# A change to a kernel

A Trainium2 kernel in Tile. Each change is traced through the code before it is run; then its result is given, and at the end why.

## The inputs

From the reference program:

~~~python
D_MODEL = 1024
BATCH = 1
SEQ = 2048
DEPTH = 1
DEC_BATCH = 8
DEC_SEQ = 8
PAST_LEN = 8192
PAGE_SIZE = 128
HEAD_DIM = 64
ATT_HEADS = 8
ATT_W = ATT_HEADS * HEAD_DIM
RWKV_HEADS = 8
RWKV_W = RWKV_HEADS * HEAD_DIM
MIX_W = ATT_W + RWKV_W
DIL_BRANCHES = ((128, 1), (512, 4), (2048, 16))
MAX_WINDOW = 2048
ROT_DIM = HEAD_DIM // 4
ROPE_THETA = 500000.0
DECAY_LORA = 64
AAA_LORA = 64
GATE_LORA = 128
RWKV_IN = 3 * RWKV_W + DECAY_LORA + AAA_LORA + GATE_LORA
IN_W = 3 * ATT_W + RWKV_IN
D_FF = 4 * D_MODEL
NORM_EPS = 1e-6
LNX_EPS = 64e-5
kernel_name = 'hybrid_dilated_attn_rwkv7_step'
_drawn_inputs = setup_inputs
def setup_inputs(seed: int = 0) -> dict:
    key = jax.random.key(seed)
    ks = jax.random.split(key, 32)
    f32 = jnp.float32
    nrm = lambda kk, shape, s: jax.random.normal(kk, shape, f32) * s
    WB = min(MAX_WINDOW, PAST_LEN)
    return {
        'x_prompt': nrm(ks[0], (BATCH, SEQ, D_MODEL), 1.0),
        'x_sample': nrm(ks[1], (DEC_BATCH, DEC_SEQ, D_MODEL), 1.0),
        'cache_k': nrm(ks[2], (DEPTH, DEC_BATCH, WB, ATT_HEADS, HEAD_DIM), 1.0),
        'cache_v': nrm(ks[3], (DEPTH, DEC_BATCH, WB, ATT_HEADS, HEAD_DIM), 1.0),
        'state_wkv': nrm(ks[4], (DEPTH, DEC_BATCH, RWKV_HEADS, HEAD_DIM, HEAD_DIM), 0.3),
        'state_shift': nrm(ks[5], (DEPTH, DEC_BATCH, RWKV_IN), 1.0),
        'c_prompt': nrm(ks[6], (BATCH, D_MODEL), 1.0),
        'c_sample': nrm(ks[7], (DEC_BATCH, D_MODEL), 1.0),
        'norm1_g': 1.0 + nrm(ks[8], (DEPTH, D_MODEL), 0.05),
        'norm2_g': 1.0 + nrm(ks[9], (DEPTH, D_MODEL), 0.05),
        'w_ada': nrm(ks[10], (DEPTH, D_MODEL, 6 * D_MODEL), 0.5 * D_MODEL ** -0.5),
        'b_ada': nrm(ks[11], (DEPTH, 6 * D_MODEL), 0.02),
        'w_in': nrm(ks[12], (DEPTH, D_MODEL, IN_W), D_MODEL ** -0.5),
        'w_out': nrm(ks[13], (DEPTH, MIX_W, D_MODEL), MIX_W ** -0.5),
        'mu': jax.random.uniform(ks[14], (DEPTH, RWKV_IN), f32),
        'w0': jax.random.uniform(ks[15], (DEPTH, RWKV_W), f32, -4.0, 1.0),
        'w2': nrm(ks[16], (DEPTH, DECAY_LORA, RWKV_W), 0.5 * DECAY_LORA ** -0.5),
        'a0': nrm(ks[17], (DEPTH, RWKV_W), 0.5),
        'a2': nrm(ks[18], (DEPTH, AAA_LORA, RWKV_W), 0.5 * AAA_LORA ** -0.5),
        'g2': nrm(ks[19], (DEPTH, GATE_LORA, RWKV_W), GATE_LORA ** -0.5),
        'k_k': 0.85 + nrm(ks[20], (DEPTH, RWKV_W), 0.1),
        'k_a': 1.0 + nrm(ks[21], (DEPTH, RWKV_W), 0.1),
        'r_k': nrm(ks[22], (DEPTH, RWKV_HEADS, HEAD_DIM), 0.1),
        'lnx_g': 1.0 + nrm(ks[23], (DEPTH, RWKV_W), 0.05),
        'lnx_b': nrm(ks[24], (DEPTH, RWKV_W), 0.02),
        'w_ff1': nrm(ks[25], (DEPTH, D_MODEL, D_FF), D_MODEL ** -0.5),
        'w_ff2': nrm(ks[26], (DEPTH, D_FF, D_MODEL), D_FF ** -0.5),
        'normf_g': 1.0 + nrm(ks[27], (D_MODEL,), 0.05),
    }
def setup_inputs(seed=0):
    import zlib
    import numpy as np
    out = dict(_drawn_inputs(seed))
    spreads = {}
    factors = {'cache_k': 3.057, 'lnx_g': 8.0, 'lnx_b': 34.024, 'norm2_g': 3.293}
    for name, (base, spread) in spreads.items():
        noise = np.random.default_rng([zlib.crc32(name.encode()), seed]).standard_normal(out[name].shape)
        drawn = base * np.exp(spread * noise) if base else spread * noise
        out[name] = __import__('jax').numpy.asarray(drawn.astype(out[name].dtype))
    for name, factor in factors.items():
        out[name] = (out[name] * factor).astype(out[name].dtype)
    return out
~~~

## The kernel

This version passes the check below. Parts that the changes do not touch are left out, as marked.

~~~python
from contextlib import ExitStack
from itertools import chain
import numpy as np
import concourse.bass as bass
import concourse.tile as tile
from concourse import mybir
F32 = mybir.dt.float32
F32R = mybir.dt.float32r
BF16 = mybir.dt.bfloat16
AF = mybir.ActivationFunctionType
ALU = mybir.AluOpType
AX = mybir.AxisListType
PSUM = bass.MemoryType.PSUM
DRAM = bass.MemoryType.DRAM
D = 1024
KD = 8
SEQ = 2048
NS = 64
NB = 8
HD = 64
ATT = 512
RIN = 1792
RB = 14
# ... lines 24 to 40 left out
def _consts():
# ... lines 42 to 48 left out
    c["masks"] = np.tile(np.concatenate([strict, incl], 1), (2, 1))
    b = (s // 8 == t // 8).astype(f)
    c["masks_s"] = np.tile(np.concatenate([strict * b, incl * b], 1), (2, 1))
# ... lines 52 to 61 left out
    c["rope"] = np.concatenate([np.cos(ang), np.sin(ang)], 1).astype(f)
# ... lines 63 to 88 left out
    c["maskb"] = ((np.arange(128) % 64)[:, None] // 8 == np.arange(8)[None]).astype(f)
# ... lines 90 to 105 left out
class Step:
    def __init__(self, tc, I, O):
        self.tc, self.nc, self.I, self.O = tc, tc.nc, I, O
# ... lines 109 to 111 left out
    def plan(self, t0, t1, n):
        self.pl = [t0, (t1 - t0) / n]
        self.tick()
    def tick(self):
        self.tc.cur_priority = (1 << 20) + int(100 * self.pl[0])
        self.pl[0] += self.pl[1]
    def pool(self, name, bufs=1, space=None):
# ... lines 119 to 121 left out
        nc, I = self.nc, self.I
# ... lines 123 to 139 left out
    def params(self, G, psp):
        nc = self.nc
        rows = {"b_ada": "bada", "norm1_g": "g1", "norm2_g": "g2n", "mu": "mu", "w0": "w0", "a0": "a0", "k_k": "k_k",
                "k_a": "k_a", "r_k": "r_k", "lnx_g": "lg", "lnx_b": "lb"}
        t = G.tile([128, 128], F32, name="prow", tag="prow")
        at, n = {}, 0
# ... lines 146 to 152 left out
        pt = psp.tile([128, 128], F32, name="prps", tag="tr")
# ... lines 154 to 165 left out
    def ada_c(self, G, psp):
        nc, c = self.nc, self.c
        cs = G.tile([72, 3, 128], F32, name="cs", tag="h32")
# ... lines 169 to 175 left out
        pt = psp.tile([128, 72], F32, name="cps", tag="tr")
# ... lines 177 to 186 left out
    def ada_part(self, m, G, psp, nk, load):
        nc = self.nc
        pt = psp.tile([128, 256], F32, name="mps", tag=self.ada_ps)
        for i in range(KD // nk):
            w = load(i)
            self.tc.cur_priority += ML
            for k in range(nk * i, nk * (i + 1)):
                for q in range(4):
                    nc.tensor.matmul(
                        pt[32 * q:32 * q + 32], self.cT[:, k], w[:, k - nk * i, 256 * q:256 * q + 256],
                        start=k == 0, stop=k == KD - 1, tile_position=(0, 32 * q),
# ... lines 198 to 200 left out
        ms = G.tile([128, 256], F32, name="ms", tag="pev")
# ... lines 202 to 205 left out
        sl = slice(8 * m, 8 * m + 8)
        nc.vector.tensor_tensor(
            self.ada[:, sl].rearrange("p (q h) i -> p h q i", h=2),
            mt[:, :, :, 0:9],
            self.bada[:, sl].rearrange("p (q h) -> p h q", h=2)[:, :, :, None].to_broadcast([128, 2, 4, 9]),
# ... lines 211 to 213 left out
    def ada_rest(self, G, psp):
        for m in range(2, 6):
            yield from self.ada_part(m, G, psp, 1, lambda i: self.ada_load(m, i, G, "stg", 1))
# ... lines 217 to 229 left out
    def norm_A(self, xt, rows, pool):
        nc = self.nc
        sq = pool.tile([128, D], BF16, name="sqj", tag=SQ if "rlu" in pool.b else "h32")
        st = pool.tile([128, 2], F32, name="st", tag="st")
        ss, rs = st[0:rows, 0:1], st[0:rows, 1:2]
        nc.scalar.activation(sq[0:rows], xt, AF.Square, accum_out=ss)
        nc.scalar.activation(rs, ss, AF.Ln, scale=1.0 / D, bias=self.eps[0:rows])
        nc.scalar.activation(rs, rs, AF.Exp, scale=-0.5)
        nc.scalar.activation(xt, xt, AF.Copy, scale=rs)
    def norm_B(self, xt, pool, rows, A, B, hhi, hlo, c0, sample, psp, pstag):
        nc = self.nc
        h32 = pool.tile([128, KD, 128], F32, name="h32", tag="h32")
        for hb in range(2):
            pt = psp.tile([128, 4, 128], F32, name="trps", tag=pstag)
            for k in range(4):
                kk = 4 * hb + k
                self.tc.cur_priority += TL
                nc.tensor.transpose(pt[:, k, 0:rows], xt[:, kk * 128:(kk + 1) * 128], self.ident[0:rows, 0:rows])
                self.tc.cur_priority -= TL
            if not sample:
                for k in range(4):
                    kk = 4 * hb + k
                    nc.vector.tensor_scalar(
                        h32[:, kk, 0:rows], pt[:, k, 0:rows], A[:, kk, 0:1], B[:, kk, 0:1], op0=ALU.mult, op1=ALU.add
                    )
            else:
                sl = slice(4 * hb, 4 * hb + 4)
                for k in range(4):
                    kk = 4 * hb + k
                    o = h32[:, kk, 0:rows].rearrange("p (b i) -> p b i", i=8)
# ... lines 260 to 268 left out
            sl = slice(4 * hb, 4 * hb + 4)
            hi, lo = hhi[:, sl, c0:c0 + rows], hlo[:, sl, c0:c0 + rows]
            nc.scalar.activation(hi, h32[:, sl, 0:rows], AF.Copy)
            eng = nc.vector if hb else nc.gpsimd
            eng.tensor_tensor(lo, h32[:, sl, 0:rows], hi.bitcast(F32), op=ALU.subtract)
        if NH:
            return
        hi, lo = hhi[:, :, c0:c0 + rows], hlo[:, :, c0:c0 + rows]
        nc.scalar.activation(hi, h32[:, :, 0:rows], AF.Copy)
        eng = nc.vector if (c0 // 128) % 2 else nc.gpsimd
        eng.tensor_tensor(lo, h32[:, :, 0:rows], hi.bitcast(F32), op=ALU.subtract)
# ... lines 280 to 287 left out
    def x_tile(self, j, X, norm=True):
        xt = X.tile([128, D], F32, name="xt", tag="xt")
        self.nc.sync.dma_start(xt, self.I["x_prompt"][0, 128 * j:128 * (j + 1)])
        if norm:
            self.norm_A(xt, 128, X)
        return xt
    def w_in(self, c0, G):
# ... lines 295 to 299 left out
        for h in range(2):
            sl = slice(128 * h, 128 * h + 128)
            sg = G.tile([128, KD, 128], F32, name="stg", tag="stg")
            src = self.I["w_in"][0][:, c0 + 128 * h:c0 + 128 * h + 128]
            nc.sync.dma_start(sg, src.rearrange("(k p) c -> p k c", p=128))
            self.split(hi[:, :, sl], lo[:, :, sl], sg)
        return hi, lo
    def in_stage(self, s, G, psg, x0=(), first=None):
        nc, I, O = self.nc, self.I, self.O
        last = s == SEQ // TS - 1
        T = TS + (NS if last else 0)
        t0 = s * TS
        NW = TS + NS
        hhi = G.tile([128, KD, NW], F32R, name="hhi", tag="hhi", bufs=1)
        hlo = G.tile([128, KD, NW], F32R, name="hlo", tag="hlo", bufs=1)
        xs = [(I["x_prompt"][0, t0 + 128 * j:t0 + 128 * (j + 1)], 128, False) for j in range(4)]
        if last:
            xs.append((I["x_sample"].rearrange("b i d -> (b i) d"), NS, True))
        pend = None
        for j, (src, rows, smp) in enumerate(xs + [(None, 0, False)]):
            if src is not None:
                if j < len(x0):
                    xt = x0[j]
                    if j > 1:
# ... lines 324 to 326 left out
                        self.norm_A(xt, rows, G)
                else:
                    xt = G.tile([128, D], F32, name="xt", tag="xt")[0:rows]
                    nc.sync.dma_start(xt, src)
                    self.norm_A(xt, rows, G)
                new = (xt, G, rows, self.A1, self.B1, hhi, hlo, 128 * j, smp, psg, "tr")
# ... lines 333 to 341 left out
        for pb in (6, 0, 1, 2, 3, 4, 5):
            cols = self.halves(T) if last or pb == 6 else [(0, TS)]
            hi, lo = wblock(3 * ATT + pb * 256)
            evs = [G.tile([128, NW], F32, name="pev", tag="pev", bufs=2) for _ in range(2)]
            for c0, n in cols:
                for h in range(2):
                    pt = psg.tile([128, 512], F32, name="mmps", tag="mm")
                    wsl = slice(128 * h, 128 * h + 128)
                    self.mm3(
# ... lines 351 to 353 left out
                        lambda k: hhi[:, k, c0:c0 + n],
                        lambda k: hlo[:, k, c0:c0 + n],
# ... lines 356 to 365 left out
        rope = G.tile([128, 5, 16], F32, name="rope", tag="rope", bufs=2)
        nc.sync.dma_start(rope[:, 0:4], I["rope"][t0:t0 + TS].rearrange("(j p) e -> p j e", p=128))
        if last:
            nc.sync.dma_start(rope[0:NS, 4], I["rope"][SEQ:SEQ + NS])
        for cb in range(6):
            hi, lo = wblock(cb * 256)
            kind, hh = cb // 2, (cb % 2) * 256
            for jp in range(3 if last else 2):
                nj, rows = (2, 128) if jp < 2 else (1, NS)
                pt = psg.tile([128, 2, 256], F32, name="mmps", tag="mm")
                for j in range(nj):
                    tok = slice(128 * (2 * jp + j), 128 * (2 * jp + j) + rows)
                    self.mm3(
                        pt[0:rows, j],
                        lambda k: hhi[:, k, tok],
                        lambda k: hlo[:, k, tok],
# ... lines 382 to 385 left out
                ev = G.tile([128, 2, 256], F32, name="qev", tag="pev", bufs=2)
                e = ev[0:rows, 0:nj]
                nc.scalar.activation(e, pt[0:rows, 0:nj], AF.Copy, scale=-0.125 if kind == 0 else 1.0)
                if kind < 2:
                    e4 = e.rearrange("p j (h e) -> p j h e", e=HD)
                    rp = rope[0:rows, 2 * jp:2 * jp + nj]
# ... lines 392 to 394 left out
                    rt = G.tile([128, 4, 64], F32, name="rt", tag="rt", bufs=2)
                    r4 = [rt[0:rows, i].rearrange("p (j h e) -> p j h e", h=4, e=8)[:, 0:nj] for i in range(4)]
# ... lines 397 to 408 left out
                        else O["k_win" if kind == 1 else "v_win"][0, 0].rearrange("t h e -> t (h e)")[r0:r0 + 256, hh:hh + 256]
                    )
                    nc.sync.dma_start(dst.rearrange("(j p) c -> p j c", p=128), ev)
                else:
                    dst = (
                        self.qd[SEQ:SEQ + NS, hh:hh + 256]
                        if kind == 0
                        else O["k_new" if kind == 1 else "v_new"][0].rearrange("b i h e -> (b i) (h e)")[:, hh:hh + 256]
                    )
                    nc.sync.dma_start(dst, e[:, 0])
    def rwkv_setup(self):
        nc, I, c = self.nc, self.I, self.vc
        def cst(key, shape, src=None):
            t = c.tile(shape, F32, name="r_" + key)
            nc.sync.dma_start(t, I[key] if src is None else src)
            return t
        self.masks = cst("masks", [128, 128])
        self.masks_s = cst("masks_s", [128, 128])
        self.reset = cst("reset", [128, 512])
        self.bones_r = c.tile([128, 128], F32R, name="bones_r")
        nc.gpsimd.dma_start(self.bones_r, I["bones"])
        self.bones = self.bones_r.bitcast(F32)
        self.cent = c.tile([128, 128], F32R, name="cent")
        nc.vector.scalar_tensor_tensor(self.cent, self.bones, -1.0 / 64, self.ident, op0=ALU.mult, op1=ALU.add)
        self.wa2 = c.tile([128, ATT], F32, name="wa2")
        nc.sync.dma_start(self.wa2[0:64], I["w2"][0])
        nc.sync.dma_start(self.wa2[64:128], I["a2"][0])
        self.g2 = cst("g2", [128, ATT], I["g2"][0])
        self.om = c.tile([128, RB], F32, name="om")
        nc.vector.tensor_scalar(self.om, self.mu, -1.0, 1.0, op0=ALU.mult, op1=ALU.add)
        nc.vector.tensor_scalar(self.om[0:64, 12:13], self.om[0:64, 12:13], 2.0, None, op0=ALU.mult)
        nc.vector.tensor_scalar(self.mu[0:64, 12:13], self.mu[0:64, 12:13], 2.0, None, op0=ALU.mult)
        self.nkk = c.tile([128, 4], F32, name="nkk")
        nc.vector.tensor_scalar(self.nkk, self.k_k, -1.0, None, op0=ALU.mult)
# ... lines 443 to 448 left out
    def rw_load(self, V, g, r0, n, tag):
        nc = self.nc
        if g >= 0:
            raw = V.tile([128, n, 129], F32, name="raw", tag=tag)
            src = self.Pd[r0:r0 + n * 128]
            t0 = g * 128
            if g == 0:
                nc.gpsimd.memset(raw[:, :, 0:1], 0.0)
                nc.sync.dma_start(raw[:, :, 1:129], src[:, 0:128].rearrange("(k p) t -> p k t", p=128))
            else:
                nc.sync.dma_start(raw, src[:, t0 - 1:t0 + 128].rearrange("(k p) t -> p k t", p=128))
            return raw[:, :, 0:128], raw[:, :, 1:129]
        raw = V.tile([128, n, 8, 9], F32, name="raws", tag=tag)
        for k in range(n):
            rs = slice(r0 + k * 128, r0 + (k + 1) * 128)
            nc.sync.dma_start(raw[:, k, :, 1:9], self.Ps[rs].rearrange("p (b i) -> p b i", i=8))
        nc.vector.tensor_copy(raw[:, :, :, 0], self.shT[:, r0 // 128:r0 // 128 + n])
        return raw[:, :, :, 0:8], raw[:, :, :, 1:9]
    def rw_mix(self, V, g, b0, n, tag, out):
        nc = self.nc
        prev, cur = self.rw_load(V, g, 128 * b0, n, "raw")
# ... lines 470 to 484 left out
    def rw_elem(self, V, psv, g):
        nc = self.nc
        S = g < 0
        W, seg, nch = (64, 8, 1) if S else (128, 64, 2)
        ns = 4 * W // seg
        N = 4 * W
        def e2(name, dt=F32):
            return V.tile([128, 4, W], dt, name=name, tag="e2")
# ... lines 493 to 495 left out
        lm = V.tile([128, 2, W], F32, name="lm", tag="lm")
        self.rw_mix(V, g, 12, 2, "rawl", lm)
        sg = V.tile([128, 2, W], F32, name="sgl", tag="sgl")
        lt = V.tile([128, 2, W], F32, name="lt", tag="lm")
        self.sigmoid(sg, lm, lt)
        nc.vector.tensor_scalar(sg[0:64, 0], sg[0:64, 0], 2.0, -1.0, op0=ALU.mult, op1=ALU.add)
        r["gl"] = sg[:, 1]
        xx = V.tile([128, 2, 4, W], F32, name="xx", tag="xx")
        for i, (lo, src, bias) in enumerate(((0, sg, self.w0), (64, lm, self.a0))):
# ... lines 505 to 513 left out
            nc.vector.tensor_tensor(xx[:, i], pt, bias[:, :, None].to_broadcast([128, 4, W]), op=ALU.add)
        xt = V.tile([128, 2, 4, W], F32, name="xt2", tag="xx")
        f4 = lambda t: t.rearrange("p a h t -> p (a h t)")
        self.sigmoid(f4(xx), f4(xx), f4(xt))
        cum = fl(xt[:, 0])
        nc.vector.tensor_tensor_scan(cum, self.reset_s if S else self.reset, fl(xx[:, 0]), 0.0, op0=ALU.mult, op1=ALU.add)
        Dt = V.tile([128, ns, seg + 1], F32, name="Dt", tag="Dt")
        nc.vector.memset(Dt[:, :, 0:1], 1.0)
        nc.scalar.activation(Dt[:, :, 1:seg + 1], cum.rearrange("p (s i) -> p s i", i=seg), AF.Exp, scale=-CD)
        Di = fl(xx[:, 0])
        nc.scalar.activation(Di, cum, AF.Exp, scale=CD)
        a = xx[:, 1]
        mk = e2("mk")
        self.rw_mix(V, g, 4, 4, "raw", mk)
        sq = e2("sq")
        for hp in range(4):
            nc.scalar.activation(sq[:, hp], mk[:, hp], AF.Square, scale=self.k_k[:, hp:hp + 1])
        pt = psv.tile([128, 4, W], F32, name="ssps", tag="e")
        if "s" in FR:
            self.head_sums(pt, sq, e2("sqh", F32R), e2("sql", F32R), nc.vector)
        else:
            nc.tensor.matmul(fl(pt), self.bones, fl(sq), start=True, stop=True)
        kk, mr = e2("kk"), e2("mr")
# ... lines 537 to 549 left out
        F = V.tile([128, 4, nch, 128], F32, name="F", tag="F")
        bk = V.tile([128, 4, nch, 128], F32, name="bk", tag="bk")
        self.rw_mix(V, g, 0, 4, "raw", mr)
        sv = lambda t: t.rearrange("p h (s i) -> p (h s) i", i=64)
        Fv = F.rearrange("p h c t -> p (h c) t")
        Bv = bk.rearrange("p h c t -> p (h c) t")
        if S:
            al = F[:, :, 0, 0:64].rearrange("p h (b i) -> p h b i", i=8)
            rl = F[:, :, 0, 64:128].rearrange("p h (b i) -> p h b i", i=8)
            D4 = Dt.rearrange("p (h b) i -> p h b i", b=8)
# ... lines 560 to 564 left out
        else:
            nc.vector.tensor_tensor(Fv[:, :, 0:64], sv(kk), Dt[:, :, 0:64], op=ALU.mult)
            nc.vector.tensor_tensor(Fv[:, :, 64:128], sv(mr), Dt[:, :, 1:65], op=ALU.mult)
        nc.vector.scalar_tensor_tensor(kk, kk, -1.0, a, op0=ALU.mult, op1=ALU.mult)
        Dv = xx[:, 0].rearrange("p h (s i) -> p (h s) i", i=64)
        nc.vector.tensor_tensor(Bv[:, :, 0:64], sv(kk), Dv, op=ALU.mult)
        nc.vector.tensor_tensor(Bv[:, :, 64:128], sv(kp), Dv, op=ALU.mult)
        for hp in range(4):
            nc.vector.scalar_tensor_tensor(
                mr[:, hp], mr[:, hp], self.r_k[:, hp:hp + 1], kp[:, hp], op0=ALU.mult, op1=ALU.mult
            )
        mv = e2("mv")
        self.rw_mix(V, g, 8, 4, "raw", mv)
        r.update(F=F, bk=bk, mr=mr, mv=mv, Dt=Dt)
        return r
    def rw_mats(self, V, psv, r, nch, masks):
        nc = self.nc
        F, bk = r["F"], r["bk"]
        F1 = V.tile([128, 4, nch, 128], F32, name="F1", tag="F1")
        nc.sync.dma_start(F1[0:64], F[64:128])
        UV = V.tile([128, nch, 8, 64], F32, name="UV", tag="UV") if "UV" not in r else r["UV"]
# ... lines 586 to 592 stand in the diff
            for c in range(nch):
                for hp in range(4):
                    nc.tensor.transpose(pt[:, c, hp], bk[o:o + 64, hp, c], self.ident[o:o + 64, o:o + 64])
            nc.scalar.activation(bkT[:, :, 4 * par:4 * par + 4], pt, AF.Copy)
        for c in range(nch):
            pt = psv.tile([128, 4, 128], F32, name="vtps", tag="e")
            for hp in range(4):
                nc.tensor.transpose(pt[0:64, hp], r["mv"][:, hp, 64 * c:64 * c + 64], self.ident)
            nc.scalar.activation(
                UV[64:128, c].rearrange("p h e -> p (h e)"), pt[0:64].rearrange("p h e -> p (h e)"), AF.Copy
            )
            for par in (1, 0):
                o = 64 * par
                pt = psv.tile([128, 4, 128], F32, name="aps", tag="e")
                for hp in range(4):
# ... lines 608 to 618 stand in the diff
        nc, mr, mv = self.nc, r["mr"], r["mv"]
        W = mr.shape[2]
        fl = lambda t: t.rearrange("p h t -> p (h t)")
        pt = psv.tile([128, 4, W], F32, name="bops", tag="e")
        if "b" in FR or "B" in FR:
            hl = [V.tile([128, 4, W], F32R, name=n, tag="e2") for n in ("bnh", "bnl")]
            self.head_sums(pt, mr, *hl, nc.gpsimd if "B" in FR else nc.vector)
        else:
            nc.tensor.matmul(fl(pt), self.bones, fl(mr), start=True, stop=True)
        r["bv"] = bv = V.tile([128, 4, W], F32, name="bv", tag="bv")
        nc.vector.tensor_tensor(bv, pt, mv, op=ALU.mult)
    def rw_solve(self, V, psv, r, nch):
        nc = self.nc
        AT = r["AT"]
        nu = nch * 8
        L = 2 * nu
        R = 128 // L
# ... lines 636 to 642 stand in the diff
        T = sol[:, 1024:1280].rearrange("p (j i) -> p j i", i=32)
        tmp = sol[:, 1280:1376]
        TZ = sol[:, 0:64 * nu].rearrange("p (b u j) -> p b u j", b=2, j=32)
        nc.sync.dma_start(
            sol[:, 0:1024], dA.rearrange("u b s t -> (u b) (s t)")[None].to_broadcast([R, L, 1024])
        )
        nc.gpsimd.memset(sol[:, 1024:1280], 0.0)
        for g in range(4):
            nc.gpsimd.memset(sol[32 * g:32 * g + 32, 1024 + g:1280:36], 1.0)
        for s in range(31):
            m, n = 31 - s, s // 4 + 1
            t3 = tmp[:, 0:m * n].rearrange("p (j i) -> p j i", i=m)
            nc.vector.tensor_tensor(
                t3,
                A[:, s:s + 1, s + 1:32].to_broadcast([128, n, m]),
                T[:, 0:n, s:s + 1].to_broadcast([128, n, m]),
                op=ALU.mult,
            )
            nc.vector.tensor_tensor(T[:, 0:n, s + 1:32], T[:, 0:n, s + 1:32], t3, op=ALU.add)
        nc.sync.dma_start(dT, sol[0:dT.shape[0], 1024:1280])
        dv = dT.rearrange("(g x u b) (j i) -> g x b j u i", x=R // 4, u=nu, b=2, i=32)
# ... lines 664 to 676 stand in the diff
            nc.tensor.matmul(pz[64:96, u], TZ[96:128, 0, u], AT[96:128, u, 32:64], start=True, stop=True, tile_position=(96, 64))
        nc.scalar.activation(AT[64:96, :, 32:64], pz[64:96], AF.Copy)
    def rw_chunk(self, V, psv, r, c, nxt, po):
        nc = self.nc
        F, F1, bkT, AT, AO, UV, DC = (r[k] for k in ("F", "F1", "bkT", "AT", "AO", "UV", "DC"))
        unit = lambda h: (c * 2 + h % 2) * 4 + h // 2
        Fh = lambda h: (F1 if h % 2 else F)[:, h // 2, c]
        odd = lambda t, q: t.rearrange("p (k q) e -> p q k e", q=2)[:, q]
        px = psv.tile([128, 4, 64], F32, name="px", tag="c")
        for h in range(8):
            o = 64 * (h % 2)
            nc.tensor.matmul(
                px[o:o + 64, h // 2], Fh(h)[:, 0:64], UV[:, c, h], start=True, stop=True, tile_position=(0, o)
            )
        for h in range(8):
            o = 64 * (h % 2)
            nc.tensor.matmul(
                po[o:o + 64, h // 2, 64 * c:64 * c + 64], UV[:, c, h], Fh(h)[:, 64:128],
                start=c == 0 and h < 2, stop=False, tile_position=(0, o),
            )
        xs = V.tile([128, 8, 64], F32, name="xs", tag="xs")
        x4 = xs.rearrange("p (q k) e -> p q k e", q=2)
        s0 = xs[0:64]
# ... lines 700 to 702 left out
        nc.gpsimd.tensor_tensor(s0, UV[0:64, c], dcb, op=ALU.mult)
        pu = psv.tile([128, 4, 64], F32, name="pu", tag="c")
        for h in range(8):
            o = 64 * (h % 2)
            nc.tensor.matmul(
                pu[o:o + 64, h // 2], AT[64:128, unit(h)], x4[64:128, h % 2, h // 2],
                start=True, stop=True, tile_position=(64, o),
            )
        for q in range(2):
            nc.scalar.activation(odd(UV[0:64, c], q), pu[64 * q:64 * q + 64], AF.Copy)
        ps = psv.tile([128, 4, 64], F32, name="psS", tag="c")
        for h in range(8):
            o = 64 * (h % 2)
            nc.tensor.matmul(
                ps[o:o + 64, h // 2], bkT[:, c, (h % 2) * 4 + h // 2], UV[:, c, h],
                start=True, stop=True, tile_position=(0, o),
# ... lines 719 to 724 left out
        for h in range(8):
            o = 64 * (h % 2)
            nc.tensor.matmul(
                po[o:o + 64, h // 2, 64 * c:64 * c + 64], UV[0:64, c, h], AO[:, unit(h)],
                start=False, stop=c == 1 and h >= 6, tile_position=(0, o),
            )
    def rw_out(self, V, psv, r, W, c0, po, extra=None):
        nc = self.nc
        fl = lambda t: t.rearrange("p h t -> p (h t)")
        def e2(name, dt=F32):
            return V.tile([128, 4, W], dt, name=name, tag="e2")
        hr, lr, xc, rs = e2("hi", F32R), e2("lo", F32R), e2("xc"), e2("rs")
# ... lines 737 to 767 left out
        for hp in range(4):
            h1 = slice(hp, hp + 1)
            nc.vector.scalar_tensor_tensor(xc[:, hp], xc[:, hp], self.lg[:, h1], r["bv"][:, hp], op0=ALU.mult, op1=ALU.add)
            nc.vector.scalar_tensor_tensor(xc[:, hp], xc[:, hp], self.lb[:, h1], pg[:, hp], op0=ALU.add, op1=ALU.mult)
        nc.sync.dma_start(self.mixd[512:1024, c0:c0 + W].rearrange("(k p) t -> p k t", p=128), xc)
    def rwkv_window(self, w, V, psv):
        nc = self.nc
        g0 = 4 * w
        nxt = self.rw_elem(V, psv, g0)
        UV = V.tile([128, 2, 8, 64], F32, name="UV", tag="UV")
        if w == 0:
            nc.vector.memset(UV[0:64, 0], 0.0)
        else:
            nc.vector.tensor_copy(UV[0:64, 0], self.state)
        for g in range(g0, g0 + 4):
            if g > g0:
                self.tick()
            r = nxt
            r["UV"] = UV
            DC = V.tile([128, 2, 8], F32, name="DC", tag="DC")
            for par in range(2):
                for c in range(2):
                    for o in (0, 64) if par else (0,):
                        nc.gpsimd.tensor_copy(
                            DC[o:o + 64, c].rearrange("p (k q) -> p k q", q=2)[:, :, par],
                            r["Dt"][64 * par:64 * par + 64, :, 64].rearrange("p (k c) -> p k c", c=2)[:, :, c],
                        )
            r["DC"] = DC
            self.rw_mats(V, psv, r, 2, self.masks)
            self.rw_solve(V, psv, r, 2)
            if g < g0 + 3:
                nxt = self.rw_elem(V, psv, g + 1)
                UV = V.tile([128, 2, 8, 64], F32, name="UV", tag="UV")
                out = UV[0:64, 0]
            else:
                out = self.state
            po = psv.tile([128, 4, 128], F32, name="ops", tag="p")
            self.rw_chunk(V, psv, r, 0, r["UV"][0:64, 1], po)
            self.rw_chunk(V, psv, r, 1, out, po)
            self.rw_out(V, psv, r, 128, 128 * g, po)
        if w == 3:
            S = self.state
            pt = psv.tile([128, 4, 64], F32, name="stps", tag="e")
            for hp in range(4):
                nc.tensor.transpose(pt[:, hp], S[:, 2 * hp:2 * hp + 2].rearrange("p h e -> p (h e)"), self.ident[0:64, 0:64])
            so = V.tile([128, 4, 64], F32, name="so", tag="e2")
            nc.vector.tensor_copy(so, pt)
            nc.sync.dma_start(self.O["wkv_prompt"][0, 0].rearrange("(k q) i j -> (q i) k j", q=2), so)
    def att_setup(self):
        nc, I, c = self.nc, self.I, self.vc
# ... lines 818 to 829 left out
    def att_window(self, w, hp, V, psv):
# ... lines 831 to 863 left out
        w1 = lambda t: t.rearrange("p (i r a) -> p i r a", r=4, i=4)
        for d, e in ((qs1, qs), (ql1, ql)):
            nc.vector.tensor_copy(w1(d[:, 0]), v1(e[:, 0]))
            nc.scalar.activation(w1(d[:, 1]), v1(e[:, 1]), AF.Copy)
# ... lines 868 to 942 left out
        def values(j0, jb, pT):
            for j, (_, v, out) in enumerate(jb):
                o = 64 * (j % 2)
                nc.tensor.matmul(
                    out[o:o + 64], v[:, o:o + 64], pT[:, j],
                    start=j0 + j < 2, stop=j0 + j >= len(jobs) - 2, tile_position=(0, o),
# ... lines 949 to 968 left out
        pl = psv.tile([128, 512], F32, name="plps", tag="x")
        for r in range(4):
            for h in range(2):
                o = 64 * h
                nc.tensor.matmul(
                    pl[o:o + 64, 128 * r:128 * r + 128], l2[:, h, r:r + 1].to_broadcast([128, 64]), self.ident,
                    start=True, stop=True, tile_position=(0, o),
                )
        rl = V.tile([128, 512], F32, name="rl", tag="rl")
        nc.scalar.activation(rl, pl, AF.Copy)
        at = V.tile([128, 512], F32, name="at", tag="at")
# ... lines 980 to 982 left out
    def rwkv_sample(self, V, psv):
        nc, I, O = self.nc, self.I, self.O
        ident = self.ident
        st = V.tile([8, RIN], F32, name="st8", tag="st8")
        nc.sync.dma_start(st, I["state_shift"][0])
        pt = psv.tile([128, RB, 8], F32, name="shps", tag="x")
        for k in range(RB):
            nc.tensor.transpose(pt[:, k], st[:, 128 * k:128 * k + 128], ident[0:8, 0:8])
        self.shT = V.tile([128, RB, 8], F32, name="shT", tag="shT")
        nc.vector.tensor_copy(self.shT, pt)
        pl = V.tile([128, RB, NS], F32, name="pl", tag="pl")
        nc.sync.dma_start(pl, self.Ps.rearrange("(k p) t -> p k t", p=128))
        ll = V.tile([128, RB, 8], F32, name="ll", tag="ll")
        nc.vector.tensor_copy(ll, pl.rearrange("p k (b i) -> p k b i", i=8)[:, :, :, 7])
        so = V.tile([8, RIN], F32, name="so8", tag="st8")
        for k0 in range(0, RB, 4):
            n = min(4, RB - k0)
            pt = psv.tile([8, 4, 128], F32, name="slps", tag="x")
            for k in range(n):
                nc.tensor.transpose(pt[:, k], ll[:, k0 + k], ident)
            nc.vector.tensor_copy(so[:, 128 * k0:128 * (k0 + n)], pt[:, 0:n].rearrange("p k c -> p (k c)"))
        nc.sync.dma_start(O["shift_sample"][0], so)
        self.reset_s = V.tile([128, 256], F32, name="reset_s", tag="reset_s")
        nc.vector.memset(self.reset_s, 1.0)
        nc.vector.memset(self.reset_s[:, ::8], 0.0)
        maskb = V.tile([128, 8], F32, name="maskb", tag="maskb")
        nc.sync.dma_start(maskb, I["maskb"])
        S0 = V.tile([64, 8, 8, 64], F32, name="S0", tag="S0")
        sw = I["state_wkv"][0].rearrange("b (k q) i j -> (q i) b k j", q=2)
        for b in range(8):
            sl = V.tile([128, 4, 64], F32, name="sl", tag="sl")
            nc.sync.dma_start(sl, sw[:, b])
            pt = psv.tile([64, 4, 128], F32, name="s0ps", tag="x")
            for hp in range(4):
                nc.tensor.transpose(pt[:, hp], sl[:, hp], ident)
            self.evac(S0[:, b].rearrange("p (k q) i -> p k (q i)", q=2), pt)
        r = self.rw_elem(V, psv, -1)
        self.rw_mats(V, psv, r, 1, self.masks_s)
        self.rw_solve(V, psv, r, 1)
        F, F1, bkT, AT, AO, UV = (r[k] for k in ("F", "F1", "bkT", "AT", "AO", "UV"))
        Fh = lambda h: (F1 if h % 2 else F)[:, h // 2, 0]
        unit = lambda h: (h % 2) * 4 + h // 2
        xo = V.tile([128, 4, 2, 64], F32, name="xo", tag="xo")
        pt = psv.tile([128, 4, 2, 64], F32, name="xops", tag="x")
        for h in range(8):
            o = 64 * (h % 2)
            for b in range(8):
                nc.tensor.matmul(
                    pt[o:o + 64, h // 2, :, 8 * b:8 * b + 8],
                    S0[:, b, h],
                    Fh(h)[0:64].rearrange("p (a t) -> p a t", a=2)[:, :, 8 * b:8 * b + 8],
                    start=True,
                    stop=True,
                    tile_position=(0, o),
                )
        nc.vector.tensor_copy(xo, pt)
        xs = V.tile([128, 8, 64], F32, name="xs", tag="xs")
        xv = xs.rearrange("p (k q) i -> p k q i", q=2)
        for par in range(2):
            o = 64 * par
            pt = psv.tile([64, 4, 64], F32, name="xtps", tag="x")
            for hp in range(4):
                nc.tensor.transpose(pt[:, hp], xo[o:o + 64, hp, 0], ident[o:o + 64, o:o + 64])
            nc.vector.tensor_copy(xv[64:128, :, par], pt)
        px = psv.tile([128, 8, 64], F32, name="px", tag="c")
        for h in range(8):
            nc.tensor.matmul(px[0:64, h], Fh(h)[64:128, 0:64], UV[64:128, 0, h], start=True, stop=True, tile_position=(64, 0))
        nc.vector.tensor_tensor(xs[64:128], px[0:64], xs[64:128], op=ALU.add)
        pu = psv.tile([128, 8, 64], F32, name="pu", tag="c")
        for h in range(8):
            nc.tensor.matmul(pu[0:64, h], AT[64:128, unit(h)], xs[64:128, h], start=True, stop=True, tile_position=(64, 0))
        nc.vector.tensor_copy(UV[0:64, 0], pu[0:64])
        for k in range(2):
            po = psv.tile([128, 4, 64], F32, name="ops", tag="p")
            for h in range(8):
                o = 64 * (h % 2)
                lhs, rhs = (UV[0:64, 0, h], AO[:, unit(h)]) if k else (UV[64:128, 0, h], Fh(h)[64:128, 64:128])
                nc.tensor.matmul(po[o:o + 64, h // 2], lhs, rhs, start=True, stop=True, tile_position=(64 - 64 * k, o))
            if k == 0:
                nc.vector.tensor_tensor(xo[:, :, 1], po, xo[:, :, 1], op=ALU.add)
        DC = V.tile([64, 8, 8], F32, name="DCs", tag="DCs")
        for par in range(2):
            nc.gpsimd.tensor_copy(
                DC.rearrange("p b (k q) -> p k q b", q=2)[:, :, par],
                r["Dt"][64 * par:64 * par + 64, :, 8].rearrange("p (k b) -> p k b", b=8),
            )
        for h in range(8):
            um = V.tile([128, 8, 64], F32, name="um", tag="um")
            nc.vector.tensor_tensor(
                um, UV[:, 0, h:h + 1].to_broadcast([128, 8, 64]), maskb[:, :, None].to_broadcast([128, 8, 64]), op=ALU.mult
            )
            ps = psv.tile([64, 8, 64], F32, name="snps", tag="x")
            nc.tensor.matmul(ps.rearrange("p b i -> p (b i)"), bkT[:, 0, unit(h)], um.rearrange("p b i -> p (b i)"), start=True, stop=True)
            nc.vector.tensor_tensor(S0[:, :, h], ps, S0[:, :, h], op=ALU.add)
            nc.vector.tensor_tensor(S0[:, :, h], S0[:, :, h], DC[:, :, h, None].to_broadcast([64, 8, 64]), op=ALU.mult)
        ow = O["wkv_sample"][0].rearrange("b (k q) i j -> (q i) b k j", q=2)
        for b in range(8):
            pt = psv.tile([128, 4, 64], F32, name="swps", tag="x")
            for hp in range(4):
                nc.tensor.transpose(pt[:, hp], S0[:, b, 2 * hp:2 * hp + 2].rearrange("p q i -> p (q i)"), ident[0:64, 0:64])
            sl = V.tile([128, 4, 64], F32, name="sl", tag="sl")
            self.evac(sl, pt)
            nc.sync.dma_start(ow[:, b], sl)
        self.rw_out(V, psv, r, 64, SEQ, po, extra=xo)
    def att_sample(self, V, psv):
        nc, I, O = self.nc, self.I, self.O
# ... lines 1089 to 1110 left out
        at = V.tile([128, 4, NS], F32, name="ats", tag="ats")
# ... lines 1112 to 1115 left out
        for b in range(8):
# ... lines 1117 to 1132 left out
            for i, (c0, n) in enumerate(((0, 512), (512, 512), (1024, 256))):
                pt = psv.tile([128, 512], F32, name="ssps", tag="e")
                for hp in range(4):
                    nc.tensor.matmul(
                        pt[32 * hp:32 * hp + 32, 0:n], qb[:, hp, b], kT[:, hp, c0:c0 + n],
                        start=True, stop=True, tile_position=(0, 32 * hp),
                    )
                if i == 2:
                    for hp in range(4):
                        nc.tensor.matmul(
                            pt[32 * hp:32 * hp + 32, 256:264], qb[:, hp, b], kn[:, hp, 8 * b:8 * b + 8],
                            start=True, stop=True, tile_position=(0, 32 * hp),
# ... lines 1145 to 1167 left out
            for j in range(11):
                rw = 128 if j < 10 else 8
                v = vts[j] if j < 10 else vn
                for hp in range(4):
                    nc.tensor.matmul(
                        po[32 * hp:32 * hp + 32], pT[0:rw, j, 32 * hp:32 * hp + 32], v[0:rw, 128 * hp:128 * hp + 128],
                        start=j == 0, stop=j == 10, tile_position=(0, 32 * hp),
# ... lines 1175 to 1207 left out
    def wload(self, src, n, G):
        nc = self.nc
        nk = 1024 // n
        sg = G.tile([128, nk, n], F32, name="stg", tag="stg")
# ... lines 1212 to 1217 left out
    def mlp_tiles(self, T, H):
        hhi = H.tile([128, KD, T], F32R, name="h2hi", tag="h2h", bufs=1)
        hlo = H.tile([128, KD, T], F32R, name="h2lo", tag="h2l", bufs=1)
        return hhi, hlo
    def halves(self, T):
        return [(0, 256), (256, T - 256)] if T > 320 else [(0, T)]
    def mlp_mix(self, tiles, bufs, G):
        nc = self.nc
        hhi, hlo = bufs[0:2]
# ... lines 1227 to 1233 left out
        for c0, t0, n in runs:
            nk = min(KD, 1024 // n)
            for k in range(0, KD, nk):
                sg = G.tile([128, nk, n], F32, name="stg", tag="stg")
# ... lines 1238 to 1241 left out
                self.split(hhi[:, k:k + nk, c0:c0 + n], hlo[:, k:k + nk, c0:c0 + n], sg, eng)
    def mlp_prep(self, tiles, bufs, P, G, psg):
        nc, I = self.nc, self.I
        hhi, hlo, acc = bufs
        T = sum(n for _, n, _ in tiles)
# ... lines 1247 to 1249 left out
        for c0, n in self.halves(T):
            if c0:
                self.tick()
            for ob in range(KD):
                hi, lo = self.wload(I["w_out"][0][:, 128 * ob:128 * ob + 128], 128, G)
                pt = psg.tile([128, 512], F32, name="mmps", tag="mm")
                self.mm3(
                    pt[:, 0:n], lambda k: hi[:, k], lambda k: lo[:, k],
                    lambda k: hhi[:, k, c0:c0 + n], lambda k: hlo[:, k, c0:c0 + n], KD,
# ... lines 1259 to 1265 left out
            for tk, rows, s in part + [(0, 0, False)]:
                if rows:
                    xt = self.resid(acc, c, rows, xs_(tk, rows, s), P, psg)
                    nc.sync.dma_start(self.x2d[tk:tk + rows], xt)
                    self.norm_A(xt, rows, P)
                    new = (xt, P, rows, self.A2, self.B2, hhi, hlo, c, s, psg, "tr")
# ... lines 1272 to 1275 left out
    def mlp_ff(self, tiles, bufs, P, G, psg):
        nc, I, O = self.nc, self.I, self.O
        hhi, hlo, acc = bufs
        T = sum(n for _, n, _ in tiles)
# ... lines 1280 to 1286 left out
        def ff1(fbs, cols):
            W = []
# ... lines 1289 to 1293 left out
            for c0, n in cols:
                for hi, lo, hd in W:
                    hh, hl = hd[:, 0], hd[:, 1]
                    pt = psg.tile([128, 512], F32, name="mmps", tag="mm")
                    self.mm3(
                        pt[:, 0:n], lambda k: hi[:, k], lambda k: lo[:, k],
                        lambda k: hhi[:, k, c0:c0 + n], lambda k: hlo[:, k, c0:c0 + n], KD,
# ... lines 1301 to 1332 left out
        for tk, rows, s in tiles:
            xt = self.resid(acc, c, rows, self.x2d[tk:tk + rows], P, psg)
            yt = P.tile([128, D], F32, name="yt", tag="h32")
            st = P.tile([128, 2], F32, name="st", tag="st")
            ss, rs = st[0:rows, 0:1], st[0:rows, 1:2]
            nc.scalar.activation(yt[0:rows], xt, AF.Square, accum_out=ss)
            nc.scalar.activation(rs, ss, AF.Ln, scale=1.0 / D, bias=self.eps[0:rows])
            nc.scalar.activation(rs, rs, AF.Exp, scale=-0.5)
            nc.vector.scalar_tensor_tensor(yt[0:rows], xt, rs, gf[0:rows], op0=ALU.mult, op1=ALU.mult)
            nc.sync.dma_start(ys_(tk, rows, s), yt[0:rows])
            c += rows
    def resid(self, acc, c, rows, src, G, psg):
        nc = self.nc
        xt = G.tile([128, D], F32, name="xt", tag="xt")[0:rows]
        nc.sync.dma_start(xt, src)
        for hb in range(2):
# ... lines 1349 to 1353 left out
            sl = slice(512 * hb, 512 * hb + 512)
            nc.vector.tensor_tensor(xt[:, sl], pt[0:rows].rearrange("p k c -> p (k c)"), xt[:, sl], op=ALU.add)
        return xt
class Tags:
    def __init__(self, pool, bufs):
        self.p, self.b, self.alias = pool, bufs, {}
    def tile(self, shape, dt, name, tag, bufs=None):
        tag = self.alias.get(tag, tag)
        return self.p.tile(shape, dt, name=name, tag=tag, bufs=bufs or self.b[tag])
def tile_hybrid_step(tc, I, O):
    nc = tc.nc
    S = Step(tc, I, O)
    S.setup()
    S.solve_eng = nc.vector
    S.x2d = S.dr.tile([SEQ + NS, D], F32, name="x2d")
    psg = S.pool("psg", 2, PSUM)
    psv = PTags(S.pool("psv", 1, PSUM))
    left = lambda name: tc.tile_pool(name=name, bufs=1, side="left", reuse_waits="tile")
    right = lambda name: tc.tile_pool(name=name, bufs=1, side="right", reuse_waits="tile")
    vs = ExitStack()
    S.vc = vs.enter_context(right("vconst"))
    S.state = S.vc.tile([64, 8, 64], F32, name="state")
# ... lines 1376 to 1382 stand in the diff
    S.ada_c(G, psg)
    S.ada_ps = "mm"
    par = S.params(X, psg)
    wa = []
    for i in range(8):
        wa.append(S.ada_load(i // 4, i % 4, X, "wada", 2))
        if i == 3:
            x0 = [S.x_tile(j, X) for j in range(2)]
        run(par, 2)
    w0 = S.w_in(3 * ATT + 6 * 256, G)
    x0 += [S.x_tile(j, X, False) for j in range(2, 4)]
    for m in range(2):
        full(S.ada_part(m, G, psg, 2, lambda i: wa[4 * m + i]))
# ... lines 1396 to 1408 stand in the diff
            for hp in range(4):
                if hp:
                    S.tick()
                S.att_window(w, hp, V, psv)
    def sample():
        with right("rws") as p:
            b = {k: 1 for k in RW}
            b.update(
                e2=13, UV=1, st8=1, shT=1, pl=1, ll=1, reset_s=1, maskb=1, S0=1, sl=2, xo=1, DCs=1, um=2, lm=2, xx=2,
            )
            S.rwkv_sample(Tags(p, b), psv)
        with right("ats") as p:
            S.tick()
            S.att_sample(
                Tags(p, dict(mask_s=1, qb=1, kn=1, qst=1, ats=1, ksT=1, kst=4, vst=12, vn=2, ss=1, ms4=2, lsum=2, psT=1, obs=1)),
                psv,
            )
    pt = lambda a, n: [(a + 128 * i, 128, False) for i in range(n)]
    gs = [pt(512 * w, 4) for w in range(3)] + [pt(1536, 2) + [(SEQ, NS, True)], pt(1792, 2)]
    MG = dict(h2h=1, h2l=1, acc=1, wh=3, wl=3, stg=2, hid=NHID, st=4, rlu=2)
    gm = ExitStack()
    M = {}
    for tok in ORDER.split():
        tok, _, at = tok.partition("@")
        t0, t1 = (float(t) for t in at.split("-"))
        if tok[0] in "ipfm":
            t0, t1 = t0 - GL, t1 - GL
        S.plan(t0, t1, dict(r=4, a=4, s=2, i=14, m=1, p=2, f=8)[tok[0]])
        if tok[0] == "i":
# ... lines 1438 to 1440 left out
            S.in_stage(w, G, psg, *((x0, w0) if w == 0 else ()))
# ... lines 1442 to 1449 left out
            if w == 3:
                gin.close()
                G = Tags(gm.enter_context(left("gm")), MG)
                G.alias.update(h32="hid", xt="hid")
# ... lines 1454 to 1460 left out
        elif tok[0] == "m":
            w = int(tok[1])
            if w == len(gs) - 1:
                vs.close()
                X = Tags(gm.enter_context(right("last")), {**MG, "hid": 5, "stg": 3, "wh": 4, "wl": 4, "rlu": 2})
                X.alias.update(h32="hid", xt="hid")
                B = S.mlp_tiles(sum(n for _, n, _ in gs[w]), X)
                G = X
# ... lines 1469 to 1483 left out
    def tile(self, shape, dt, name, tag, bufs=None):
        return self.other.get(tag, self.base).tile(shape, dt, name, tag, bufs)
class PTags:
    def __init__(self, pool):
        self.p, self.n = pool, 0
    def tile(self, shape, dt, name, tag):
        if tag == "x":
            tag = "eec"[self.n % 3]
            self.n += 1
        return self.p.tile(shape, dt, name=name, tag=tag, bufs=dict(e=2, c=1, p=1)[tag])
_INS = [
    "x_prompt", "x_sample", "cache_k", "cache_v", "state_wkv", "state_shift", "c_prompt", "c_sample",
    "norm1_g", "norm2_g", "w_ada", "b_ada", "w_in", "w_out", "mu", "w0", "w2", "a0", "a2", "g2",
# ... lines 1497 to 1510 left out
def kernel(**inputs):
# ... lines 1512 to 1514 left out
    arrays, I, O = {}, {}, {}
    for name in _INS + list(_CONST):
        a = np.ascontiguousarray(_CONST[name] if name in _CONST else inputs[name])
        arrays[f"in_{name}_dram"] = a
        I[name] = nc.dram_tensor(f"in_{name}_dram", a.shape, mybir.dt.from_np(a.dtype), kind="ExternalInput").ap()
# ... lines 1520 to 1525 left out
~~~

## The check

Each version is built for the chip and then run in the instruction-level simulator with its race detector on. The run must end, and the outputs must be finite and agree with the reference within bounds. A version can fail by a data race, a semaphore race, a deadlock, NaN or inf, wrong values, a read of memory that it has not written, or a refusal by the build. The simulator fills memory that was never written with NaN and refuses most reads of bytes that still belong to an earlier tile. Tile gives a tile its slot at its first write; tiles of one tag take their slots in the order in which the code first writes them, while other ready work may be reordered; a deadlock over slots is found when the kernel is built.

## Change 1, to the kernel above

~~~diff
--- before.py
+++ after.py
@@ -586,7 +586,6 @@
         r["UV"] = UV
         bkT = V.tile([128, nch, 8, 64], F32, name="bkT", tag="bkT")
         AT = V.tile([128, nch * 8, 64], F32, name="AT", tag="AT")
-        AO = V.tile([64, nch * 8, 64], F32, name="AO", tag="AO")
         for par in range(2):
             o = 64 * par
             pt = psv.tile([128, nch, 4, 64], F32, name="btps", tag="e")
@@ -608,11 +607,11 @@
                     nc.tensor.matmul(pt[:, hp], bk[o:o + 64, hp, c], F[o:o + 64, hp, c], start=True, stop=True)
                 u = (c * 2 + par) * 4
                 mb = lambda lo, a, n: masks[lo:lo + 64, None, a:a + n].to_broadcast([64, 4, n])
-                nc.vector.tensor_tensor(AT[0:64, u:u + 4], pt[0:64, :, 0:64], mb(0, 0, 64), op=ALU.mult)
-                nc.vector.tensor_tensor(AO[:, u:u + 4], pt[0:64, :, 64:128], mb(0, 64, 64), op=ALU.mult)
+                nc.vector.tensor_tensor(AT[64:128, u:u + 4], pt[0:64, :, 0:64], mb(0, 0, 64), op=ALU.mult)
+                nc.vector.tensor_tensor(AT[0:64, u:u + 4], pt[0:64, :, 64:128], mb(0, 64, 64), op=ALU.mult)
                 dst = (F1 if par else F)[64:128, :, c]
                 nc.vector.tensor_tensor(dst, pt[64:128], mb(64, 0, 128), op=ALU.mult)
-        r.update(F1=F1, bkT=bkT, AT=AT, AO=AO)
+        r.update(F1=F1, bkT=bkT, AT=AT, AO=AT[0:64])
         if BO == 0:
             self.rw_bonus(V, psv, r)
     def rw_bonus(self, V, psv, r):
@@ -636,7 +635,7 @@
         dA = self.dr.tile([nu, 2, 32, 32], F32, name="dA", tag="dA", bufs=3)
         for b in range(2):
             o = 32 * b
-            nc.sync.dma_start(dA[:, b].rearrange("u s t -> s u t"), AT[o:o + 32, :, o:o + 32])
+            nc.sync.dma_start(dA[:, b].rearrange("u s t -> s u t"), AT[64 + o:96 + o, :, o:o + 32])
         dT = self.dr.tile([128, 256], F32, name="dT", tag="dT", bufs=3)
         sol = V.tile([128, 1376], F32, name="sol", tag="sol", bufs=1)
         A = sol[:, 0:1024].rearrange("p (i j) -> p i j", j=32)
@@ -664,13 +663,13 @@
         for b in range(2):
             for g in range(4):
                 nc.sync.dma_start(AT[64 + 32 * b + g:96 + 32 * b:4, :, 32 * b:32 * b + 32], dv[g, 0, b])
-        nc.vector.transpose(TZ[0:32, 0], AT[64:96, :, 0:32])
+        nc.vector.transpose(TZ[64:96, 0], AT[64:96, :, 0:32])
         if BO == 1:
             self.rw_bonus(V, psv, r)
         nc.vector.memset(AT[96:128, :, 0:32], 0.0)
         pz = psv.tile([128, nu, 32], F32, name="zps", tag="c")
         for u in range(nu):
-            nc.tensor.matmul(pz[96:128, u], AT[0:32, u, 32:64], TZ[0:32, 0, u], start=True, stop=True, tile_position=(0, 96))
+            nc.tensor.matmul(pz[96:128, u], AT[64:96, u, 32:64], TZ[64:96, 0, u], start=True, stop=True, tile_position=(64, 96))
         nc.scalar.activation(TZ[96:128, 0], pz[96:128], AF.Copy)
         pz = psv.tile([128, nu, 32], F32, name="zps", tag="c")
         for u in range(nu):
@@ -1376,7 +1375,7 @@
     gin = ExitStack()
     G = Tags(
         gin.enter_context(left("gin")),
-        dict(hhi=1, hlo=1, stg=2, xt=2, h32=3, st=4, w0=2, w1=2, pev=2, rope=2, rt=2),
+        dict(hhi=1, hlo=1, stg=2, xt=2, h32=2, st=4, w0=2, w1=2, pev=2, rope=2, rt=2),
     )
     start = ExitStack()
     X = Tags(start.enter_context(right("start")), dict(wada=8, xt=4, h32=1, st=4, prow=1))
@@ -1396,13 +1395,13 @@
     S.ada_ps = "tr"
     S.A1, S.B1 = S.mod(0, 1, S.g1, "A1")
     RW = dict(
-        raw=2, rawl=1, e2=8, F=2, bk=1, F1=1, bkT=1, AT=1, AO=1, UV=2, xx=2, Dt=1, lm=2, sgl=2, bv=1, xs=1,
+        raw=2, rawl=1, e2=8, F=2, bk=1, F1=2, bkT=2, AT=2, UV=2, xx=2, Dt=1, lm=2, sgl=2, bv=2, xs=1,
         DC=2, sol=1,
     )
     AT = dict(V1=2, V2=2, kT=1, qs=2, ql=2, qt=2, m1=9, s1=2, s2=2, pT=2, rl=1, at=1)
     def rwkv(w):
         with right(f"rw{w}") as p:
-            S.rwkv_window(w, Tags(p, RW), psv)
+            S.rwkv_window(w, Tags(p, {**RW, "e2": 6, "lm": 1} if w == 3 else RW), psv)
     def att(w):
         with right(f"at{w}") as p:
             V = Tags(p, {**AT, "V1": 1, "V2": 1} if w == 3 else AT)
~~~

### Trace

1. The hunks, in order.
 - `rw_mats` (586): the `AO` tile `[64, nch*8, 64]` is gone.
 - `rw_mats` (608): the masked strict part goes to `AT[64:128]` and the masked inclusive part to `AT[0:64]`. `r["AO"]` becomes the view `AT[0:64]`.
 - `rw_solve` (636): the DMA into `dA` reads `AT[64+o:96+o, :, o:o+32]`.
 - `rw_solve` (664): the transpose writes `TZ[64:96, 0]`, and the first `zps` matmul takes both operands from partitions 64:96 at tile (64, 96).
 - Pool `gin`: `h32` goes from 3 to 2.
 - `RW`: `F1`, `bkT`, `AT` and `bv` go from 1 to 2, and `AO` is dropped. Window 3 gets `e2=6` and `lm=1` in place of 8 and 2.

2. Does the new `AT` half get its values in time? For nch=2, c=0, par=1, u=4, the vector op writes `AT[64:128, 4:8]` from `pt[0:64, :, 0:64]`. For c=1, par=0, u=8, and the last trip is c=1, par=1, u=12, so all 16 units are written. One input is PSUM and one is an SBUF mask at partition 0, so the two-SBUF-input quadrant rule of the Trainium skill's VectorE page does not apply. A start 64 partitions above the input also occurs in the sample path (`xs[64:128]` from `px[0:64]`). This closes.

3. Do the diagonal-block writes destroy a needed value?
 - `dA` for b=0 reads partitions 64:96, columns 0:32. For b=1 it reads 96:128, columns 32:64.
 - The later DMAs `AT[64 + 32 * b + g:96 + 32 * b:4, :, 32 * b:32 * b + 32]` write exactly those two blocks. Their data come through `dA`, `sol` and `dT`, so they follow the reads by data.
 - The upper-right block, 64:96 by 32:64, keeps its original values until `nc.scalar.activation(AT[64:96, :, 32:64], pz[64:96], AF.Copy)`. That copy depends on the second matmul, which depends on `TZ[96:128, 0]`, which depends on the first matmul that reads the block.
 - The lower-left block is set to zero and no printed line reads its old value.
 Every quarter of the final `AT[64:128]` is rewritten, so `rw_chunk` and the sample path find the same matrix as before.

4. Are the solve operands legal? `TZ` is a view of `sol[:, 0:64*nu]`. With nu=16, `TZ[64:96, 0]` covers columns 0:512 on partitions 64:96. The old contents are `A`, read by the 31 recurrence trips on the same tile, so Tile orders the write. Both operands of the first matmul start at 64 and the output starts at 96, matching `tile_position=(64, 96)`, as the TensorE page requires. The second product uses row tile 96 in another `zps` tile, which gets the single `c` slot only after the first is read. With nu=8 the same indices hold.

5. Who reads `AO`? `rw_chunk` and `rwkv_sample` use `AO[:, unit(h)]` as a 64x64 operand on partitions 0:64, beside `UV[0:64]`. `AT[0:64]` has that shape. No solve line writes partitions 0:64 of `AT`. The sample dict is built from the keys of `RW`, and no printed tile asks for tag `AO`. Closed.

6. Space. In bytes per partition, `F1`, `bkT` and `AT` add 4096 each, `bv` adds 2048 and `AO` frees 4096, so the net growth is 10240. Window 3 gives back 4096 from `e2` and 1024 from `lm`, leaving +5120. `gin` frees 4096. The constant and attention pools are partly left out, so no total can be formed.

7. Does `h32=2` block? In `in_stage` the `sqj` tile dies after its Square, and the `h32` tile dies after the split. The printed pipelining needs one of each at a time, which is two slots. Left-out lines in `ada_c` may add users, but nothing printed shows a third live tile.

8. Does `e2=6` block in window 3? When `rw_out(g)` runs, `mr` and `mv` of group g+1 are live, and `hi`, `lo`, `xc`, `rs` make six. In `rw_elem`, `mk`, `sq`, `sqh`, `sql`, `kk`, `mr` are six at most from the printed names. It is exactly enough, with 493-495, 537-549 and 737-767 left out.

9. Does `lm=1` block in window 3? The tag has two users in each `rw_elem`: `lm = V.tile([128, 2, W], F32, name="lm", tag="lm")` and `lt = V.tile([128, 2, W], F32, name="lt", tag="lm")`. Trip g=12:
 - `self.rw_mix(V, g, 12, 2, "rawl", lm)` first writes `lm`, taking the only slot.
 - `self.sigmoid(sg, lm, lt)` reads `lm` and has `lt` as its third argument. At its first write, `lt` needs a slot of the same tag.
 - The slot is freed only after the last reader of `lm`. The loop over `((0, sg, self.w0), (64, lm, self.a0))` still uses `lm` as `src` for i=1, after the sigmoid.
 So `lt` waits for a reader that comes later in the code.

10. Could that reader run early and free the slot? If the sigmoid's write to `lt` itself reads `lm`, the instruction waits for its own completion. If it reads only `sg`, the i=1 matmul would have to run first. The i=0 matmul reads `sg`, which needs `lt`, and PSUM tiles of one tag are first written in code order, so i=1 appears to stay behind i=0. Either way the chain closes on itself. With `lm=2` in windows 0 to 2, `lt` takes the second slot and nothing waits.

11. Is `lt` really written? The body of `sigmoid` and lines 505 to 513 are left out. The sample dict starts from `{k: 1 for k in RW}` and restores `lm=2` explicitly, which fits two simultaneous tiles. The other call passes `xt2` in the same scratch position. If the scratch were never written, it would take no slot and the cycle would vanish.

12. Weighing. The `AT` relocation holds in values, order and placement. The decisive place is window 3's `lm=1`: two tiles with overlapping lives share one slot, independently of the schedule, provided the scratch is written. The forecast is a slot deadlock found at build. A tight space total, or `e2=6` being too few, remains a smaller possibility.

Verdict before the run: it deadlocks (chance of passing: 21 in 100).

### Result

The version deadlocked.

~~~text
DeadlockException: Deadlock detected!
Tile Dt_19858 (needed by I-19859, InstMemset from kernel.py::521) is waiting for a slot of tag 'Dt' (without tag= or offset=, a tile's tag is its name) of pool 'rw3' (bufs=1); all of that tag's slots are held by Dt_19544.
Tile lt_19517 (needed by I-19518, InstActivation from kernel.py::161) is waiting for a slot of tag 'lm' of pool 'rw3' (bufs=1); all of that tag's slots are held by lm_19509.
Tile raw_19824 (needed by I-19825, InstDMACopy from kernel.py::459) is waiting for a slot of tag 'raw' (without tag= or offset=, a tile's tag is its name) of pool 'rw3' (bufs=2); all of that tag's slots are held by raw_19587, raw_19607.
If the tiles on a line above must be live at the same time, raise bufs= for their tag or give some of them another tag.
  line 1521, in kernel: with tile.TileContext(nc) as tc:
~~~

## Trying a fix

Step 9 found this fault. In `rw3`, `lt_19517` waits for tag `lm`, whose only slot `lm_19509` holds; `"lm": 1` set it off. The `Dt` and `raw` lines likely follow. The scratch needs another slot; `xx` has two, without using the space given back.

~~~diff
--- before.py
+++ after.py
@@ -497,5 +497,5 @@
         self.rw_mix(V, g, 12, 2, "rawl", lm)
         sg = V.tile([128, 2, W], F32, name="sgl", tag="sgl")
-        lt = V.tile([128, 2, W], F32, name="lt", tag="lm")
+        lt = V.tile([128, 2, W], F32, name="lt", tag="xx")
         self.sigmoid(sg, lm, lt)
         nc.vector.tensor_scalar(sg[0:64, 0], sg[0:64, 0], 2.0, -1.0, op0=ALU.mult, op1=ALU.add)
~~~

`lm` keeps its single slot while `lt` takes one of the two larger `xx` slots. `xx` takes the other, and `xt2` reuses the scratch slot, whose readers in the first sigmoid need neither later tile. No pool grows, in window 3 or in the sample path. What remains is a fault that the first one may have hidden: `e2=6` is exactly enough by the printed names, and the space total cannot be formed. Chance of passing: 77 in 100.

The patched version passed the check.

The run confirms that `lt` in tag `xx` cures the deadlock, and that the pools fit with `e2=6` and window 3's `lm=1`; it was not run on a chip. Every line of the change stays. The edit reaches all windows and the sample pool, so `lt`, `xx` and `xt2` now share two slots there. The forecast's reading of the sigmoid's scratch readers rests on its left-out body.

## Why change 1 failed

A slot is released only after the last access to its tile. With one slot, the first write of the next tile of the tag must therefore not be that access or be needed by it. The stated check gives the slot at the first write; release after all accessors is not stated there, but the message fits it. Before the change, `lm=2` in every window protected the pair, and the sample pool kept its own `lm=2`.

On a chip. The build stops while the instructions are being ordered, so no program exists and nothing reaches a chip.

The trace in hindsight. Steps 9 and 10 decided it. Step 10's alternative, "If it reads only `sg`", does not arise: the message's `I-19518` comes directly after `lt_19517` in the numbering, so it is the first instruction of the sigmoid. Nothing has written `sg` by then, so the input is `lm`. Its remark on PSUM order rests on left-out lines, because the tag of that `pt` is not printed.

Step 2's "the last trip is c=1, par=1, u=12" is false: the loop is `for par in (1, 0)`, so the last trip is c=1, par=0, u=8. All 16 units are still written, so its conclusion stands.

Step 8's "It is exactly enough" was not established by its count, which leaves open what `kp` is, a name that printed lines use and whose definition is left out. The patched version keeps `e2=6` and passes, so six slots are enough; whether fewer would do is not shown.

The result settles step 11's doubt: `InstActivation` writes `lt`. The byte sums in step 6 recount correctly: 10240, then 5120. The passing run settles its open question of the total, since the patch adds no slot.

To carry over. When a change lowers the slot count of a tag, list every tile that names that tag in the code that uses the pool. Check that no tile's first write has to come while every slot is held by an earlier tile with an access that cannot finish before that write.
